# A change to a kernel

A Trainium2 kernel in Tile for eight cores. Each change is traced through the code before it is run; then its result is given, and at the end why.

## The reference

~~~python
import jax, jax.numpy as jnp
from jax import lax
import numpy as np
D_MODEL = 1024
BATCH = 1
SEQ = 512
DEPTH = 2
N_MIXERS = 2
CHUNK = 64
RMS_EPS = 1e-6
RWKV_HEAD = 64
RWKV_HEADS = D_MODEL // RWKV_HEAD
DECAY_LORA = max(32, int(round(1.8 * D_MODEL ** 0.5 / 32)) * 32)
A_LORA = max(32, int(round(1.8 * D_MODEL ** 0.5 / 32)) * 32)
GATE_LORA = max(32, int(round(0.6 * D_MODEL ** 0.8 / 32)) * 32)
GN_EPS = 64e-5
N_SHIFT_MIX = 6
SGU_BLOCK = 128
D_SGU = D_MODEL
SGU_GROUPS = 8
SGU_GROUP_DIM = D_SGU // SGU_GROUPS
LN_EPS = 1e-5
D_FF = -(-8 * D_MODEL // (3 * 256)) * 256
N_A = (DEPTH + 1) // N_MIXERS + (0 if N_MIXERS == 2 else 0)
N_B = DEPTH // N_MIXERS
kernel_name = "rwkv7_sgu_interleaved_sandwich_trunk"
def _rmsnorm(x, g):
    x32 = x.astype(jnp.float32)
    y = x32 * lax.rsqrt(jnp.mean(x32 * x32, axis=-1, keepdims=True) + RMS_EPS)
    return (y * g.astype(jnp.float32)).astype(x.dtype)
def _token_shift(x):
    return jnp.pad(x[:, :-1], ((0, 0), (1, 0), (0, 0)))
def _rwkv7_scan(r, w, k, v, a, b):
    B, T, H, N = r.shape
    def step(S, inp):
        r_t, w_t, k_t, v_t, a_t, b_t = inp
        sa = jnp.einsum('bhij,bhj->bhi', S, a_t)
        S = (S * w_t[:, :, None, :]
             + sa[..., None] * b_t[:, :, None, :]
             + v_t[..., None] * k_t[:, :, None, :])
        y = jnp.einsum('bhij,bhj->bhi', S, r_t)
        return S, y
    xs = tuple(jnp.moveaxis(t, 1, 0) for t in (r, w, k, v, a, b))
    S0 = jnp.zeros((B, H, N, N), jnp.float32)
    _, y = lax.scan(step, S0, xs)
    return jnp.moveaxis(y, 0, 1)
def _rwkv7_time_mix(x, mix, w_rkv, w0, w1, w2, a0, a1, a2, g1, g2,
                    k_k, k_a, r_k, gn_w, gn_b, w_o):
    B, T, D = x.shape
    H, N = RWKV_HEADS, RWKV_HEAD
    f32 = jnp.float32
    xx = _token_shift(x) - x
    xs = x[None] + xx[None] * mix[:, None, None, :]
    r, k, v = jnp.einsum('cbtd,cde->cbte', xs[:3], w_rkv)
    xw, xa, xg = xs[3], xs[4], xs[5]
    w_raw = (w0 + jnp.tanh(xw @ w1) @ w2).astype(f32)
    w_log = -jax.nn.softplus(-w_raw) - 0.5
    decay = jnp.exp(-jnp.exp(w_log))
    a = jax.nn.sigmoid(a0 + (xa @ a1) @ a2)
    g = jax.nn.sigmoid(xg @ g1) @ g2
    heads = lambda t: t.reshape(B, T, H, N).astype(f32)
    kk = heads(k * k_k)
    kk = kk / jnp.maximum(jnp.sqrt(jnp.sum(kk * kk, axis=-1, keepdims=True)), 1e-12)
    k = k * (1.0 + (a - 1.0) * k_a)
    r_h, k_h, v_h, a_h = heads(r), heads(k), heads(v), heads(a)
    y = _rwkv7_scan(r_h, decay.reshape(B, T, H, N), k_h, v_h, -kk, kk * a_h)
    mu = jnp.mean(y, axis=-1, keepdims=True)
    var = jnp.mean(jnp.square(y - mu), axis=-1, keepdims=True)
    y = (y - mu) * lax.rsqrt(var + GN_EPS)
    y = y * gn_w.reshape(H, N).astype(f32) + gn_b.reshape(H, N).astype(f32)
    y = y + jnp.sum(r_h * k_h * r_k.astype(f32), axis=-1, keepdims=True) * v_h
    y = y.reshape(B, T, D).astype(x.dtype)
    return (y * g) @ w_o
def _sgu_mixer(x, w_in, b_in, ln_w, ln_b, ws, bs, w_out):
    B, T, D = x.shape
    h = jax.nn.gelu(x @ w_in + b_in, approximate=False)
    u, v = jnp.split(h, 2, axis=-1)
    v32 = v.astype(jnp.float32)
    mu = jnp.mean(v32, axis=-1, keepdims=True)
    var = jnp.mean(jnp.square(v32 - mu), axis=-1, keepdims=True)
    v = ((v32 - mu) * lax.rsqrt(var + LN_EPS) * ln_w.astype(jnp.float32)
         + ln_b.astype(jnp.float32)).astype(x.dtype)
    n_blk = T // SGU_BLOCK
    vb = v.reshape(B, n_blk, SGU_BLOCK, SGU_GROUPS, SGU_GROUP_DIM)
    chunk_id = jnp.arange(SGU_BLOCK) // CHUNK
    mask = chunk_id[None, :] <= chunk_id[:, None]
    ws_m = jnp.where(mask[None], ws, jnp.zeros((), ws.dtype))
    s = jnp.einsum('gij,bnjgc->bnigc', ws_m, vb) + bs.T[None, None, :, :, None]
    s = s.reshape(B, T, D_SGU)
    return (u * s) @ w_out
def _swiglu(x, w_gate, w_up, w_down):
    return (jax.nn.silu(x @ w_gate) * (x @ w_up)) @ w_down
def setup_float32(seed: int = 0) -> dict:
    key = jax.random.key(0)
    ks = jax.random.split(key, 32)
    D = D_MODEL
    nrm = lambda k, shape, scale: jax.random.normal(k, shape, jnp.float32) * scale
    return {
        "x": nrm(ks[0], (BATCH, SEQ, D), 1.0),
        "norm_gains": 1.0 + nrm(ks[1], (DEPTH, 4, D), 0.1),
        "rwkv_mix": jax.random.uniform(ks[2], (N_A, N_SHIFT_MIX, D), jnp.float32),
        "rwkv_w_rkv": nrm(ks[3], (N_A, 3, D, D), D ** -0.5),
        "rwkv_w0": jax.random.uniform(ks[4], (N_A, D), jnp.float32, -6.5, -1.5),
        "rwkv_w1": nrm(ks[5], (N_A, D, DECAY_LORA), D ** -0.5),
        "rwkv_w2": nrm(ks[6], (N_A, DECAY_LORA, D), 0.5 * DECAY_LORA ** -0.5),
        "rwkv_a0": nrm(ks[7], (N_A, D), 0.1),
        "rwkv_a1": nrm(ks[8], (N_A, D, A_LORA), D ** -0.5),
        "rwkv_a2": nrm(ks[9], (N_A, A_LORA, D), 0.5 * A_LORA ** -0.5),
        "rwkv_g1": nrm(ks[10], (N_A, D, GATE_LORA), D ** -0.5),
        "rwkv_g2": nrm(ks[11], (N_A, GATE_LORA, D), GATE_LORA ** -0.5),
        "rwkv_k_k": 0.85 + nrm(ks[12], (N_A, D), 0.05),
        "rwkv_k_a": 1.0 + nrm(ks[13], (N_A, D), 0.05),
        "rwkv_r_k": -0.04 + nrm(ks[14], (N_A, RWKV_HEADS, RWKV_HEAD), 0.02),
        "rwkv_gn_w": 1.0 + nrm(ks[15], (N_A, D), 0.1),
        "rwkv_gn_b": nrm(ks[16], (N_A, D), 0.02),
        "rwkv_w_o": nrm(ks[17], (N_A, D, D), D ** -0.5),
        "sgu_w_in": nrm(ks[18], (N_B, D, 2 * D_SGU), D ** -0.5),
        "sgu_b_in": nrm(ks[19], (N_B, 2 * D_SGU), 0.02),
        "sgu_ln_w": 1.0 + nrm(ks[20], (N_B, D_SGU), 0.1),
        "sgu_ln_b": nrm(ks[21], (N_B, D_SGU), 0.02),
        "sgu_ws": nrm(ks[22], (N_B, SGU_GROUPS, SGU_BLOCK, SGU_BLOCK), SGU_BLOCK ** -0.5),
        "sgu_bs": 1.0 + nrm(ks[23], (N_B, SGU_GROUPS, SGU_BLOCK), 0.1),
        "sgu_w_out": nrm(ks[24], (N_B, D_SGU, D), D_SGU ** -0.5),
        "ffn_w_gate": nrm(ks[25], (DEPTH, D, D_FF), D ** -0.5),
        "ffn_w_up": nrm(ks[26], (DEPTH, D, D_FF), D ** -0.5),
        "ffn_w_down": nrm(ks[27], (DEPTH, D_FF, D), D_FF ** -0.5),
    }
def reference_float32(x, norm_gains,
              rwkv_mix, rwkv_w_rkv, rwkv_w0, rwkv_w1, rwkv_w2, rwkv_a0, rwkv_a1, rwkv_a2,
              rwkv_g1, rwkv_g2, rwkv_k_k, rwkv_k_a, rwkv_r_k, rwkv_gn_w, rwkv_gn_b, rwkv_w_o,
              sgu_w_in, sgu_b_in, sgu_ln_w, sgu_ln_b, sgu_ws, sgu_bs, sgu_w_out,
              ffn_w_gate, ffn_w_up, ffn_w_down):
    for i in range(DEPTH):
        j = i // N_MIXERS
        h = _rmsnorm(x, norm_gains[i, 0])
        if i % N_MIXERS == 0:
            h = _rwkv7_time_mix(h, rwkv_mix[j], rwkv_w_rkv[j], rwkv_w0[j], rwkv_w1[j],
                                rwkv_w2[j], rwkv_a0[j], rwkv_a1[j], rwkv_a2[j], rwkv_g1[j],
                                rwkv_g2[j], rwkv_k_k[j], rwkv_k_a[j], rwkv_r_k[j],
                                rwkv_gn_w[j], rwkv_gn_b[j], rwkv_w_o[j])
        else:
            h = _sgu_mixer(h, sgu_w_in[j], sgu_b_in[j], sgu_ln_w[j], sgu_ln_b[j],
                           sgu_ws[j], sgu_bs[j], sgu_w_out[j])
        x = x + _rmsnorm(h, norm_gains[i, 1])
        h = _rmsnorm(x, norm_gains[i, 2])
        h = _swiglu(h, ffn_w_gate[i], ffn_w_up[i], ffn_w_down[i])
        x = x + _rmsnorm(h, norm_gains[i, 3])
    return x
_drawn_inputs = setup_float32
def setup_float32(seed=0):
    import zlib
    import numpy as np
    out = dict(_drawn_inputs(seed))
    spreads = {}
    factors = {'rwkv_w1': 3.001,
     'rwkv_w2': 2.974,
     'rwkv_gn_b': 2.967,
     'sgu_b_in': 4.129,
     'sgu_ln_b': 7.808}
    for name, (base, spread) in spreads.items():
        noise = np.random.default_rng([zlib.crc32(name.encode()), seed]).standard_normal(out[name].shape)
        drawn = base * np.exp(spread * noise) if base else spread * noise
        out[name] = __import__('jax').numpy.asarray(drawn.astype(out[name].dtype))
    for name, factor in factors.items():
        out[name] = (out[name] * factor).astype(out[name].dtype)
    return out
def setup_inputs():
    return {k: jnp.asarray(v).astype(jnp.bfloat16) for k, v in setup_float32(0).items()}
def reference(**inputs):
    out = reference_float32(**{k: v.astype(jnp.float32) for k, v in inputs.items()})
    return jax.tree.map(lambda v: v.astype(jnp.bfloat16), out)
~~~

## The kernel

This version passes the check below. Parts that the changes do not touch are left out, as marked.

~~~python
import math
import ml_dtypes
import numpy as np
from concourse import mybir
import concourse.bass as bass
F32 = mybir.dt.float32
BF = mybir.dt.bfloat16
AF = mybir.ActivationFunctionType
OP = mybir.AluOpType
ALL = ("core_a", "core_b", "hbm")
GROUPS = [list(range(8))]
def input_shard_spec():
# ... lines 13 to 33 left out
def kernel(tc, ins, outs):
    nc = tc.nc
    out = outs[0]
    V, S, PE, PL, SP = nc.vector, nc.scalar, nc.tensor, nc.gpsimd, nc.sync
    LAM = math.exp(-0.5)
    from contextlib import ExitStack
    with tc.sbuf_pool(name="sb", bufs=1) as pool, tc.psum_pool(name="ps", bufs=8) as pp, ExitStack() as es:
# ... lines 41 to 43 left out
        def sb(shape, dt=BF, name=None, tag=None):
            cnt[0] += 1
            name = name or f"t{cnt[0]}"
            return cur[0].tile(shape, dt, name=name, tag=tag or name)
        def keep(shape, dt=BF, name=None):
            return pool.tile(shape, dt, name=name)
        def ps(shape=(128, 512), dt=F32):
            cnt[0] += 1
            return pp.tile(list(shape), dt, name=f"ps{cnt[0]}", tag="ps")
        LNE, SIG, SIL, GEL = "natural_log_exp_and_others", "sigmoid_and_others", "silu_and_others", "gelu_and_others"
        SETOF = {AF.Ln: LNE, AF.Exp: LNE, AF.Sigmoid: SIG, AF.Tanh: SIG, AF.Silu: SIL, AF.Gelu: GEL}
# ... lines 55 to 57 left out
        def table(name):
            p_ = S.preload_act_table_set(name)
            for q_ in tstate["last"] or []:
                nosync(p_, q_, "table order")
            tstate.update(set=name, last=[p_], pre=p_)
        def act(o, i, f, **kw):
            if f in SETOF and SETOF[f] != tstate["set"]:
                table(SETOF[f])
            r_ = S.activation(o, i, f, **kw)
            if f in SETOF:
                nosync(r_, tstate["pre"], "table set")
                tstate["last"].append(r_)
            return r_
        sched = {mybir.EngineType.PE, mybir.EngineType.Activation, mybir.EngineType.DVE, mybir.EngineType.Pool}
        with tc.manual_schedule(engines=sched):
            ones = keep([128, 128], name="ones")
            V.memset(ones[:], 1.0)
            ident = keep([128, 128], name="ident")
            PL.affine_select(ident[:], ones[:], pattern=[[1, 128]], compare_op=OP.is_equal, fill=0.0, base=0, channel_multiplier=-1)
            x_sb = sb([64, 1024], name="x_sb")
            SP.dma_start(x_sb[:], ins["x"][0])
# ... lines 79 to 81 left out
            table(LNE)
# ... lines 83 to 85 left out
            SP.dma_start(wl1[:], ins["rwkv_w1"][0].rearrange("(p k) e -> p k e", p=128))
            SP.dma_start(al1[:], ins["rwkv_a1"][0].rearrange("(p k) e -> p k e", p=128))
            SP.dma_start(gl1[:], ins["rwkv_g1"][0].rearrange("(p k) e -> p k e", p=128))
            wr = sb([128, 24, 128], name="wr")
            for c in (1, 2, 0):
                SP.dma_start(wr[:, c * 8:c * 8 + 8, :], ins["rwkv_w_rkv"][0, c].rearrange("(p k) e -> p k e", p=128))
            eps6 = keep([128, 1], F32, name="eps6")
# ... lines 93 to 100 left out
            ep = [sb([128, 4, 66], name=f"ep{g}") for g in range(2)]
            for g in range(2):
                V.memset(ep[g][:, :, 0:1], 1.0)
            zer = keep([128, 128], name="zer")
# ... lines 105 to 109 left out
            cen = sb([128, 128], name="cen")
            V.scalar_tensor_tensor(cen[:], blk[:], -1.0 / 64, ident[:], OP.mult, OP.add)
            nid = sb([128, 128], name="nid")
            V.tensor_scalar(nid[:], ident[:], -1.0, None, OP.mult)
# ... lines 114 to 118 left out
            epsl = keep([128, 1], F32, name="epsl")
            V.memset(epsl[:], 1e-5)
            kbias = sb([128, 1], F32, name="kbias")
            V.memset(kbias[:], 0.5 * 20 * math.log(2.0))
            tab = np.zeros((128, 10, 64), np.float32)
            t64 = np.arange(64)
            for li, b in enumerate([1, 2, 4, 8, 16, 32]):
# ... lines 126 to 132 stand in the diff
            tabd = nc.inline_tensor(np.ascontiguousarray(tab.reshape(128, 640).astype(ml_dtypes.bfloat16)))
            lvm = sb([128, 10, 64], name="lvm")
            SP.dma_start(lvm[:].rearrange("p a b -> p (a b)"), tabd[:])
            id64 = lvm[:, 9, :]
            for i, n in enumerate(["rwkv_w0", "rwkv_a0", "rwkv_k_k", "rwkv_k_a", "rwkv_gn_w", "rwkv_gn_b", "sgu_ln_w", "sgu_ln_b"]):
                SP.dma_start(vrow[i:i + 1, :], ins[n][:, :])
            SP.dma_start(vrow[8:9, :], ins["rwkv_r_k"].rearrange("o h n -> o (h n)"))
            wa2 = sb([128, 128], name="wa2")
            SP.dma_start(wa2[0:64, :], ins["rwkv_w2"][0])
            SP.dma_start(wa2[64:128, :], ins["rwkv_a2"][0])
            g2 = sb([128, 2, 128], name="g2")
            SP.dma_start(g2[:, 0, :], ins["rwkv_g2"][0, 0:128, :])
            SP.dma_start(g2[0:32, 1, :], ins["rwkv_g2"][0, 128:160, :])
# ... lines 146 to 151 stand in the diff
                sq = sb([128, 512])
                act(sq[:], z, AF.Square)
                return sq
            def rstd_of(sq):
                pm = ps([128, 64])
                for k in range(8):
                    PE.matmul(pm[:], lhsT=ones[:], rhs=sq[:, k * 64:(k + 1) * 64], start=(k == 0), stop=(k == 7))
                ln = sb([128, 64], F32)
                act(ln[:], pm[:], AF.Ln, bias=eps6[:], scale=1.0 / 1024)
                rs = sb([128, 64], F32)
                act(rs[:], ln[:], AF.Exp, scale=-0.5)
                return rs[:].unsqueeze(1).to_broadcast([128, 8, 64])
# ... lines 164 to 171 left out
            def postnorm(z, xT, i, n):
# ... lines 173 to 179 left out
                V.tensor_tensor(xn[:], t[:].rearrange("p k t -> p (k t)"), xT[:], OP.add)
                return xn
            def gather(dst, dst_all, src, pat):
                with tc.collective(replica_groups=GROUPS, shared_outs=[dst_all], sems=1) as cc:
                    (recv,) = cc.sems
                    inc = cc.remote_dma_broadcast_einops(dst, src, remote_sem=recv, repeat=pat)
                    cc.wait_inc(recv, inc, acquire=[dst_all])
            def a2a(dst, src, pat):
                with tc.collective(replica_groups=GROUPS, shared_outs=[dst], sems=1) as cc:
                    (recv,) = cc.sems
                    inc = cc.remote_dma_broadcast_einops(dst, src, remote_sem=recv, rearrange=pat)
                    cc.wait_inc(recv, inc, acquire=[dst])
            pc = ps([128, 8, 14], BF)
            for k in range(8):
                PE.transpose(pc[:, k, :], rows[:, k::8], ident[0:14, 0:14])
            px = ps([128, 512], BF)
            for k in range(8):
                PE.transpose(px[:, k * 64:(k + 1) * 64], x_sb[:, k::8], ident[0:64, 0:64])
            cols = keep([128, 8, 14], F32, name="cols")
            V.tensor_copy(cols[:], pc[:])
            def gain(i, n):
                return cols[:, :, i * 4 + n].unsqueeze(2).to_broadcast([128, 8, 64])
            mixB = sb([128, 6, 8, 64], name="mixB")
            for m in (1, 3, 4, 5, 0, 2):
                PL.tensor_copy(mixB[:, m], cols[:, :, 8 + m].unsqueeze(2).to_broadcast([128, 8, 64]))
            h0 = prenorm(px, 0, 0)
            table(SIG)
            def mix_of(eng, m):
                eng.tensor_tensor(um[m][:, :, 2:66], h0[:], mixB[:, m], OP.mult)
                eng.tensor_tensor(dm[m][:, :, 0:64], h0[:], um[m][:, :, 2:66], OP.subtract)
            xs, xa = {}, {}
            def xs_of(eng, m):
                mix_of(eng, m)
                xs[m] = sb([128, 8, 65], name=f"xs{m}")
                eng.tensor_tensor(xs[m][:], dm[m][:, :, 0:65], um[m][:, :, 1:66], OP.add)
                xa[m] = sb([128, 8, 8, 65], name=f"xa{m}")
            lh = sb([128, 3, 65], name="lh")
            lg = sb([128, 3, 8, 65], name="lg")
            V.memset(lh[:, 2, :], 0.0)
            xs_of(V, 1)
            for m in (3, 4, 5):
                mix_of(V, m)
            xs_of(V, 0)
# ... lines 223 to 228 stand in the diff
                    PE.matmul(pl[q:q + n, c, :], lhsT=wt[:, k, o:o + n], rhs=dm[m][:, k, 0:65], start=(k == 0), stop=False)
                    PE.matmul(pl[q:q + n, c, :], lhsT=wt[:, k, o:o + n], rhs=um[m][:, k, 1:66], start=False, stop=(k == 7))
            with tc.collective(replica_groups=GROUPS, shared_outs=[xa[1][:], lg[:], xa[0][:], xa[2][:]], sems=4) as cc:
                pend = []
                def send(dst, src, i, pat):
                    inc = cc.remote_dma_broadcast_einops(dst, src, remote_sem=cc.sems[i], repeat=pat)
                    pend.append((cc.sems[i], inc, dst))
                send(xa[1][:], xs[1][:], 0, "R p k t -> S p k R t")
                mix_of(PL, 2)
                PL.tensor_tensor(xs[2][:], dm[2][:, :, 0:65], um[2][:, :, 1:66], OP.add)
                act(lh[:, 0:2, :], pl[:, 0:2, :], AF.Copy)
                act(lh[0:32, 2, :], pl[0:32, 2, :], AF.Copy)
                send(lg[:], lh[:], 1, "R p c t -> S p c R t")
                send(xa[0][:], xs[0][:], 2, "R p k t -> S p k R t")
                send(xa[2][:], xs[2][:], 3, "R p k t -> S p k R t")
                for s_, inc, dst in pend:
                    cc.wait_inc(s_, inc, acquire=[dst])
            p = ps([128, 16], BF)
            PE.transpose(p[:], vrow[:], ident[0:16, 0:16])
            vc = keep([128, 16], F32, name="vc")
            act(vc[:], p[:], AF.Copy)
            w0, a0, k_k, k_a, gn_w, gn_b, ln_w, ln_b, r_k = [vc[:, i:i + 1] for i in range(9)]
            xT = keep([128, 512], F32, name="xT0")
            V.tensor_copy(xT[:], px[:])
            oka = sb([128, 1], F32, name="oka")
            V.tensor_scalar(oka[:], k_a, -1.0, 1.0, OP.mult, OP.add)
            blkrk = sb([128, 128], name="blkrk")
            V.tensor_scalar(blkrk[:], blk[:], r_k, None, OP.mult)
            def m3(m):
# ... lines 258 to 265 stand in the diff
                    PE.matmul(t[:], lhsT=wr[:, c * 8 + k, :], rhs=xa[c][:, k, 4 * g:4 * g + 4, 0:64], start=(k == 0), stop=(k == 7))
# ... lines 267 to 295 stand in the diff
                ssm[g] = sb([128, 256], F32)
# ... lines 297 to 310 stand in the diff
                rn[g] = sb([128, 256])
                act(rn[g][:], ssm[g][:], AF.Exp, scale=-0.5, bias=kbias[:])
                en[g] = sb([128, 256])
                act(en[g][:], cs[g][:], AF.Exp, scale=LAM)
                act(ep[g][:, :, 1:65], v3(cs[g][:]), AF.Exp, scale=-LAM)
                kk[g] = sb([128, 256])
                V.tensor_tensor(kk[g][:], kkr[g][:], rn[g][:], OP.mult)
                aen[g] = sb([128, 256])
                V.tensor_tensor(aen[g][:], ag[g][:], en[g][:], OP.mult)
                Bt[g] = sb([128, 4, 64])
# ... lines 321 to 498 stand in the diff
        def gate(t):
            PL.tensor_copy(t, lg[0:1, 0, 0, 0:1])
        gate(wo[0:1, 0, 0:1]); gate(wo[0:1, 2, 0:1]); gate(wo[0:1, 4, 0:1]); gate(wo[0:1, 6, 0:1])
        for i in range(1):
# ... lines 503 to 508 stand in the diff
            for wt, nm in ((wgt, "ffn_w_gate"), (wup, "ffn_w_up")):
                src = ins[nm][i].rearrange("(p k) e -> p k e", p=128)
                for q in range(2):
                    SP.dma_start(wt[i][:, 4 * q:4 * q + 4, :], src[:, 4 * q:4 * q + 4, :])
            d = ins["ffn_w_down"][i]
            SP.dma_start(wdn[i][:, 0:2, :], d[0:256, :].rearrange("(k p) e -> p k e", p=128))
            SP.dma_start(wdn[i][0:96, 2, :], d[256:352, :])
        load_ffn(0)
        wiu = keep([128, 8, 128], name="wiu")
        wiv = keep([128, 8, 128], name="wiv")
        gate(wiu[0:1, 0, 0:1]); gate(wiv[0:1, 0, 0:1])
        wiw = ins["sgu_w_in"][0].rearrange("(p k) e -> p k e", p=128)
        SP.dma_start(wiu[:], wiw[:, :, bass.ds(pid_s * 128, 128)])
        SP.dma_start(wiv[:], wiw[:, :, bass.ds(pid_s * 128 + 1024, 128)])
        bv = keep([1, 128], name="bv")
        SP.dma_start(bv[:], ins["sgu_b_in"][:, bass.ds(pid_s * 128 + 1024, 128)])
        ws_sb = keep([128, 128], name="ws_sb")
# ... lines 526 to 531 stand in the diff
        V.tensor_copy(bu[:], p[:])
        b_u = bu[:]
        wsT = keep([128, 128], name="wsT")
        p = ps([128, 128], BF)
        PE.transpose(p[:], ws_sb[:], ident[:])
        V.tensor_copy(wsT[:], p[:])
# ... lines 538 to 540 left out
        PE.matmul(prow[:], lhsT=ones[:, 0:1], rhs=wsT[:], start=True, stop=True)
        rsrow = keep([1, 128], name="rsrow")
        V.tensor_copy(rsrow[:], prow[:])
        lbrow = keep([1, 128], name="lbrow")
        SP.dma_start(lbrow[:], ins["sgu_ln_b"][:, :])
        PE.matmul(prs[:], lhsT=lbrow[:], rhs=rsrow[:], start=True, stop=False)
        PE.matmul(prs[:], lhsT=ones[0:1, :], rhs=bs_sb[:], start=False, stop=True)
        T2 = keep([128, 128], F32, name="T2")
# ... lines 549 to 561 stand in the diff
                for k in range(8):
                    PE.matmul(z[:, d * 64:(d + 1) * 64], lhsT=w[:, k, d::8], rhs=src[:, k, :], start=(k == 0), stop=(k == 7))
            return z
        def gather_h(h, nm):
            hgx = sb([128, 8, 512], name=nm, tag="hgx" if nm != "hs" else "hs")
            gather(hgx[:], hgx[:], h[:], "R p k t -> S p k (R t)")
            return hgx
        def ffn(i, xT):
# ... lines 570 to 575 stand in the diff
                for k in range(8):
                    PE.matmul(pg_[0:n, :], lhsT=wgt[i][:, k, o:o + n], rhs=hgx[:, k, :], start=(k == 0), stop=(k == 7))
                for k in range(8):
                    PE.matmul(pu_[0:n, :], lhsT=wup[i][:, k, o:o + n], rhs=hgx[:, k, :], start=(k == 0), stop=(k == 7))
                sl = sb([128, 512])
# ... lines 581 to 584 left out
            table(LNE)
            rec = []
            for hf in range(2):
                part = sb([128, 4, 512], name=f"part{i}_{hf}", tag=f"part{hf}")
                for d4 in range(4):
                    d = hf * 4 + d4
                    pd = ps()
                    for m, (ac, n) in enumerate(acts):
                        PE.matmul(pd[:], lhsT=wdn[i][0:n, m, d::8], rhs=ac[0:n, :], start=(m == 0), stop=(m == 2))
                    if d4 % 2 == 0:
                        V.tensor_copy(part[:, d4, :], pd[:])
                    else:
                        act(part[:, d4, :], pd[:], AF.Copy)
                rc = sb([128, 8, 4, 64], name=f"rec{i}_{hf}", tag=f"rec{hf}")
# ... lines 599 to 601 left out
            for hf in range(2):
                for r in range(8):
                    PE.matmul(z[:, hf * 256:(hf + 1) * 256], lhsT=ident[:], rhs=rec[hf][:, r].rearrange("p d t -> p (d t)"), start=(r == 0), stop=(r == 7))
# ... lines 605 to 609 left out
        table(GEL)
        hs_ = gather_h(h, "hs")
        pvt = [ps([128, 128]) for _ in range(4)]
        vg = sb([128, 4, 128], F32, name="vg")
        st = sb([128, 2, 4], F32, name="st")
        for t in range(4):
            for k in range(8):
                PE.matmul(pvt[t][:], lhsT=hs_[:, k, t * 128:(t + 1) * 128], rhs=wiv[:, k, :], start=(k == 0), stop=False)
            PE.matmul(pvt[t][:], lhsT=ones[0:1, :], rhs=bv[:], start=False, stop=True)
# ... lines 619 to 628 left out
        table(LNE)
        sm = sb([128, 8], F32)
        V.tensor_reduce(sm[:], stg[:].rearrange("p r e -> p e r"), mybir.AxisListType.X, OP.add)
# ... lines 632 to 639 left out
        act(rsl[:], var[:], AF.Exp, scale=-0.5)
# ... lines 641 to 646 left out
        V.scalar_tensor_tensor(sgt[:], psg[:], ln_w, T2[:].unsqueeze(1).to_broadcast([128, 4, 128]), OP.mult, OP.add)
# ... lines 648 to 651 left out
        z = out_proj(wout, ug2)
# ... lines 653 to 657 left out
        for k in range(8):
            PE.transpose(po[:, k * 128:(k + 1) * 128], xb[:, k * 64:(k + 1) * 64], ident[:])
# ... lines 660 to 663 left out
        SP.dma_start(out[0].rearrange("(r t) d -> t r d", t=64), og[:])
~~~

## The check

Each version is built for the chip and then run in the instruction-level simulator with its race detector on. The run must end, and the outputs must be finite and agree with the reference within bounds. A version can fail by a data race, a semaphore race, a deadlock, NaN or inf, wrong values, a read of memory that it has not written, or a refusal by the build. The simulator fills memory that was never written with NaN and refuses most reads of bytes that still belong to an earlier tile. Tile gives a tile its slot at its first write; tiles of one tag take their slots in the order in which the code first writes them, while other ready work may be reordered; a deadlock over slots is found when the kernel is built.

## Change 1, to the kernel above

~~~diff
--- before.py
+++ after.py
@@ -126,7 +126,7 @@
                 m_ = ((t64[:, None] // b) % 2 == 1) & (t64[None, :] // b == t64[:, None] // b - 1)
                 tab[:, li, :] = np.tile(m_, (2, 1))
             tab[:, 0, :] *= -1.0
-            tab[:, 6, :] = np.tile(tab[0:64, 0, :].T, (2, 1))
+            tab[:, 6, :] = -np.tile(tab[0:64, 0, :].T, (2, 1))
             tab[:, 7, :] = -np.tile(t64[:, None] < t64[None, :], (2, 1)).astype(np.float32)
             tab[:, 8, :] = np.tile(t64[:, None] <= t64[None, :], (2, 1))
             tab[:, 9, :] = np.tile(np.eye(64), (2, 1))
@@ -146,6 +146,12 @@
             pid_s = SP.partition_id()
             burow = keep([1, 128], name="burow")
             SP.dma_start(burow[:], ins["sgu_b_in"][:, bass.ds(pid_s * 128, 128)])
+            wz = sb([128, 512], name="wz")
+            PL.memset(wz[:], 0.0)
+            def warm(n):
+                pz_ = ps()
+                for _ in range(n):
+                    PE.matmul(pz_[:], lhsT=ones[:], rhs=wz[:], start=True, stop=True)
             def v3(ap):
                 return ap.rearrange("p (k t) -> p k t", t=64)
             def square_of(z):
@@ -223,6 +229,7 @@
             for m in (2,):
                 xs[m] = sb([128, 8, 65], name=f"xs{m}")
                 xa[m] = sb([128, 8, 8, 65], name=f"xa{m}")
+            warm(8)
             pl = ps([128, 3, 65])
             for wt, o, n, c, q, m in ((wl1, 0, 64, 0, 0, 3), (al1, 0, 64, 0, 64, 4), (gl1, 0, 128, 1, 0, 5), (gl1, 128, 32, 2, 0, 5)):
                 for k in range(8):
@@ -258,8 +265,8 @@
                 return m.unsqueeze(1).to_broadcast([128, 4, 64])
             HR = [slice(0, 64), slice(64, 128)]
             G2 = range(2)
-            def fix(t):
-                V.tensor_tensor(t[:, :, 1:8, 0], t[:, :, 1:8, 0], t[:, :, 0:7, 64], OP.add)
+            def fix(eng, t):
+                eng.tensor_tensor(t[:, :, 1:8, 0], t[:, :, 1:8, 0], t[:, :, 0:7, 64], OP.add)
             def proj(c, g):
                 t = ps([128, 256])
                 for k in range(8):
@@ -267,29 +274,34 @@
                 return t
             def f2(t):
                 return t.rearrange("p c t -> p (c t)")
-            pk, kkr, ksq = [None] * 2, [None] * 2, [None] * 2
-            fix(xa[1])
+            pk, kkr, ksq, ssm = ([None] * 2 for _ in range(4))
+            en, rn, kk, aen, At, Bt, ka, kp, Kt, rt, Rt, rk, pr, pv, vt = ([None] * 2 for _ in range(15))
+            sg = [sb([128, 256], F32) for g in G2]
+            ag = [sb([128, 256]) for g in G2]
+            cs = [sb([128, 256], F32) for g in G2]
+            def pairs(dst, lhs, rhs, start=True):
+                for c in range(4):
+                    for r in HR:
+                        PE.matmul(dst[r, c, :], lhsT=lhs(r, c), rhs=rhs(r, c), start=start, stop=True, skip_group_check=not start)
+            fix(V, xa[1])
             for g in G2:
                 pk[g] = proj(1, g)
+            fix(V, lg)
+            lw_ = sb([64, 8, 64], name="lw_")
+            act(lw_[:], lg[0:64, 0, :, 0:64], AF.Tanh)
+            for g in G2:
                 kkr[g] = sb([128, 256])
                 V.tensor_scalar(kkr[g][:], pk[g][:], k_k, None, OP.mult)
                 ksq[g] = sb([128, 256])
                 V.tensor_tensor(ksq[g][:], kkr[g][:], kkr[g][:], OP.mult)
-            fix(lg)
-            lw_ = sb([64, 8, 64], name="lw_")
-            act(lw_[:], lg[0:64, 0, :, 0:64], AF.Tanh)
             pw_, pa_ = ps(), ps()
             PE.matmul(pw_[:], lhsT=wa2[0:64, :], rhs=lw_[:], start=True, stop=True)
             PE.matmul(pa_[:], lhsT=wa2[64:128, :], rhs=lg[64:128, 0, :, 0:64], start=True, stop=True)
-            sg = [sb([128, 256], F32) for g in G2]
-            ag = [sb([128, 256]) for g in G2]
-            cs = [sb([128, 256], F32) for g in G2]
             for g in G2:
                 act(sg[g][:], pw_[:, g * 256:g * 256 + 256], AF.Sigmoid, bias=w0)
             for g in G2:
                 act(ag[g][:], pa_[:, g * 256:g * 256 + 256], AF.Sigmoid, bias=a0)
             table(LNE)
-            ssm = [None] * 2
             for g in G2:
                 pss = ps([128, 256])
                 PE.matmul(pss[:], lhsT=blk[:], rhs=ksq[g][:], start=True, stop=True)
@@ -297,14 +309,12 @@
                 V.tensor_scalar(ssm[g][:], pss[:], 1e-24, None, OP.max)
             for g in G2:
                 V.tensor_tensor_scan(cs[g][:], cmask[:], sg[g][:], 0.0, OP.mult, OP.add)
-            fix(xa[0])
-            en, rn, kk, aen, At, Bt, ka, kp, Kt, rt, Rt, rk = ([None] * 2 for _ in range(12))
-            pr = [None] * 2
             for g in G2:
                 ka[g] = sb([128, 256])
                 V.tensor_scalar(ka[g][:], ag[g][:], k_a, oka[:], OP.mult, OP.add)
                 kp[g] = sb([128, 256])
                 V.tensor_tensor(kp[g][:], pk[g][:], ka[g][:], OP.mult)
+            fix(PL, xa[0])
             for g in G2:
                 pr[g] = proj(0, g)
                 act(ssm[g][:], ssm[g][:], AF.Ln, scale=float(2 ** 20))
@@ -321,178 +331,189 @@
                 V.tensor_tensor(f2(Bt[g][:]), kk[g][:], aen[g][:], OP.mult)
                 At[g] = sb([128, 4, 64])
                 V.tensor_tensor(At[g][:], v3(kk[g][:]), ep[g][:, :, 0:64], OP.mult)
+            gh = sb([128, 2, 8, 64], name="gh")
             for g in G2:
                 rt[g] = sb([128, 256])
                 act(rt[g][:], pr[g][:], AF.Copy)
+            act(gh[:, 0], lg[:, 1, :, 0:64], AF.Sigmoid)
+            act(gh[0:32, 1], lg[0:32, 2, :, 0:64], AF.Sigmoid)
+            table(LNE)
             LT = [sb([128, 4, 64]) for g in G2]
-            X, XT, pX, pXT = ([None] * 2 for _ in range(4))
-            def pairs(dst, lhs, rhs, start=True):
-                for c in range(4):
-                    for r in HR:
-                        PE.matmul(dst[r, c, :], lhsT=lhs(r, c), rhs=rhs(r, c), start=start, stop=True, skip_group_check=not start)
-            for g in G2:
-                pL, pLT = ps([128, 4, 64]), ps([128, 4, 64])
-                pairs(pLT, lambda r, c: Bt[g][r, c, :], lambda r, c: At[g][r, c, :])
+            X, XT, pX, pXT, pLT, pz, Z = ([None] * 2 for _ in range(7))
+            dg, MT, QT, KD, VV, RA, RU, BD, PT = ([sb([128, 4, 64], name=f"{n}{g}") for g in G2]
+                                                  for n in ("dg", "MT", "QT", "KD", "VV", "RA", "RU", "BD", "PT"))
+            for g in G2:
+                pL, pLT[g] = ps([128, 4, 64]), ps([128, 4, 64])
+                pairs(pLT[g], lambda r, c: Bt[g][r, c, :], lambda r, c: At[g][r, c, :])
                 pairs(pL, lambda r, c: At[g][r, c, :], lambda r, c: Bt[g][r, c, :])
-                V.tensor_tensor(LT[g][:], pLT[:], m3(lvm[:, 7, :]), OP.mult)
+                V.tensor_tensor(LT[g][:], pLT[g][:], m3(lvm[:, 7, :]), OP.mult)
                 X[g] = sb([128, 4, 64], name=f"X0_{g}")
                 XT[g] = sb([128, 4, 64], name=f"XT0_{g}")
                 V.tensor_tensor(X[g][:], pL[:], m3(lvm[:, 0, :]), OP.mult)
-                V.tensor_tensor(XT[g][:], pLT[:], m3(lvm[:, 6, :]), OP.mult)
                 V.tensor_tensor(X[g][:], X[g][:], m3(id64), OP.add)
+                PL.tensor_tensor(dg[g][:], ep[g][:, :, 64:65].to_broadcast([128, 4, 64]), m3(id64), OP.mult)
+                V.tensor_tensor(XT[g][:], LT[g][:], m3(lvm[:, 6, :]), OP.mult)
                 V.tensor_tensor(XT[g][:], XT[g][:], m3(id64), OP.add)
-                pX[g], pXT[g] = ps([128, 4, 64]), ps([128, 4, 64])
-                PE.matmul(f2(pX[g][:]), lhsT=ident[:], rhs=f2(X[g][:]), start=True, stop=True, skip_group_check=True)
-                PE.matmul(f2(pXT[g][:]), lhsT=ident[:], rhs=f2(XT[g][:]), start=True, stop=True, skip_group_check=True)
-            def level(li, g):
-                pz = ps([128, 4, 64])
-                Z = sb([128, 4, 64], name=f"Z{li}_{g}")
-                Xo, XTo = X[g], XT[g]
-                pairs(pz, lambda r, c: LT[g][r, c, :], lambda r, c: Xo[r, c, :])
-                V.tensor_tensor(Z[:], pz[:], m3(lvm[:, li, :]), OP.mult)
-                if li < 5:
-                    pairs(pX[g], lambda r, c: XTo[r, c, :], lambda r, c: Z[r, c, :], start=False)
-                    X[g] = sb([128, 4, 64], name=f"X{li}_{g}")
-                    act(X[g][:], pX[g][:], AF.Copy)
-                pairs(pXT[g], lambda r, c: Z[r, c, :], lambda r, c: XTo[r, c, :], start=False)
-                XT[g] = sb([128, 4, 64], name=f"XT{li}_{g}")
-                act(XT[g][:], pXT[g][:], AF.Copy)
-            dg = [sb([128, 4, 64], name=f"dg{g}") for g in G2]
-            BP = [sb([128, 4, 2, 64], name=f"BP{g}") for g in G2]
-            RH = [sb([128, 4, 2, 64], name=f"RH{g}") for g in G2]
-            KD = [sb([128, 4, 64], name=f"KD{g}") for g in G2]
-            VV = [sb([128, 4, 64], name=f"VV{g}") for g in G2]
-            MT = [sb([128, 4, 64], name=f"MT{g}") for g in G2]
-            QT = [sb([128, 4, 64], name=f"QT{g}") for g in G2]
-            pv, vt = [None] * 2, [None] * 2
-            def fill0(g):
-                PL.tensor_tensor(dg[g][:], ep[g][:, :, 64:65].to_broadcast([128, 4, 64]), m3(id64), OP.mult)
+            fix(PL, xa[2])
+            def evac(dst, lhs, rhs, mask=None):
+                pt = ps([128, 4, 64])
+                pairs(pt, lhs, rhs)
+                if mask is None:
+                    act(dst[:], pt[:], AF.Copy)
+                else:
+                    V.tensor_tensor(dst[:], pt[:], m3(lvm[:, mask, :]), OP.mult)
+            def f_kr(g):
                 Kt[g] = sb([128, 4, 64])
                 V.tensor_tensor(f2(Kt[g][:]), kp[g][:], en[g][:], OP.mult)
                 Rt[g] = sb([128, 4, 64])
                 V.tensor_tensor(Rt[g][:], v3(rt[g][:]), ep[g][:, :, 1:65], OP.mult)
                 rk[g] = sb([128, 256])
                 PL.tensor_tensor(rk[g][:], rt[g][:], kp[g][:], OP.mult)
-                if g == 0:
-                    fix(xa[2])
+            def f_v(g):
                 pv[g] = proj(2, g)
                 vt[g] = sb([128, 4, 64])
                 act(f2(vt[g][:]), pv[g][:], AF.Copy)
-            def fill1(g):
-                pt = ps([128, 4, 64])
-                pairs(pt, lambda r, c: At[g][r, c, :], lambda r, c: nid[r, r])
-                act(RH[g][:, :, 0, :], pt[:], AF.Copy)
-                pm = ps([128, 4, 64])
-                pairs(pm, lambda r, c: Kt[g][r, c, :], lambda r, c: At[g][r, c, :])
-                V.tensor_tensor(MT[g][:], pm[:], m3(lvm[:, 7, :]), OP.mult)
-                pt = ps([128, 4, 64])
-                pairs(pt, lambda r, c: vt[g][r, c, :], lambda r, c: cen[r, r])
-                act(VV[g][:], pt[:], AF.Copy)
-            def fill2(g):
-                pt = ps([128, 4, 64])
-                pairs(pt, lambda r, c: Bt[g][r, c, :], lambda r, c: dg[g][r, c, :])
-                act(BP[g][:, :, 0, :], pt[:], AF.Copy)
-                pt = ps([128, 4, 64])
-                pairs(pt, lambda r, c: Bt[g][r, c, :], lambda r, c: Rt[g][r, c, :])
-                V.tensor_tensor(BP[g][:, :, 1, :], pt[:], m3(lvm[:, 8, :]), OP.mult)
-            def fill3(g):
-                pu = ps([128, 4, 64])
-                pairs(pu, lambda r, c: MT[g][r, c, :], lambda r, c: VV[g][r, c, :])
-                act(RH[g][:, :, 1, :], pu[:], AF.Copy)
-                pt = ps([128, 4, 64])
-                pairs(pt, lambda r, c: Kt[g][r, c, :], lambda r, c: dg[g][r, c, :])
-                act(KD[g][:], pt[:], AF.Copy)
-            def fill4(g):
-                pt = ps([128, 4, 64])
-                pairs(pt, lambda r, c: Kt[g][r, c, :], lambda r, c: Rt[g][r, c, :])
-                V.tensor_tensor(QT[g][:], pt[:], m3(lvm[:, 8, :]), OP.mult)
-            for li, fill in zip(range(1, 6), (fill0, fill1, fill2, fill3, fill4)):
+            def f_ra(g):
+                evac(RA[g], lambda r, c: At[g][r, c, :], lambda r, c: nid[r, r])
+            def f_mt(g):
+                evac(MT[g], lambda r, c: Kt[g][r, c, :], lambda r, c: At[g][r, c, :], 7)
+            def f_vv(g):
+                evac(VV[g], lambda r, c: vt[g][r, c, :], lambda r, c: cen[r, r])
+            def f_bd(g):
+                evac(BD[g], lambda r, c: Bt[g][r, c, :], lambda r, c: dg[g][r, c, :])
+            def f_kd(g):
+                evac(KD[g], lambda r, c: Kt[g][r, c, :], lambda r, c: dg[g][r, c, :])
+            def f_pt(g):
+                evac(PT[g], lambda r, c: Bt[g][r, c, :], lambda r, c: Rt[g][r, c, :], 8)
+            def f_qt(g):
+                evac(QT[g], lambda r, c: Kt[g][r, c, :], lambda r, c: Rt[g][r, c, :], 8)
+            def f_ru(g):
+                evac(RU[g], lambda r, c: MT[g][r, c, :], lambda r, c: VV[g][r, c, :])
+            gg = sb([128, 512])
+            gb = sb([128, 512])
+            gw = sb([128, 512])
+            def f_gg(g):
+                pg = ps([128, 256])
+                o = slice(g * 256, g * 256 + 256)
+                PE.matmul(pg[:], lhsT=g2[:, 0, :], rhs=gh[:, 0, 4 * g:4 * g + 4, :], start=True, stop=False)
+                PE.matmul(pg[:], lhsT=g2[0:32, 1, :], rhs=gh[0:32, 1, 4 * g:4 * g + 4, :], start=False, stop=True)
+                act(gg[:, o], pg[:], AF.Copy)
+            def f_gb(g):
+                pb = ps([128, 256])
+                o = slice(g * 256, g * 256 + 256)
+                PE.matmul(pb[:], lhsT=blkrk[:], rhs=rk[g][:], start=True, stop=True)
+                V.tensor_tensor(gb[:, o], pb[:], f2(vt[g][:]), OP.mult)
+                PL.tensor_scalar(gb[:, o], gb[:, o], gn_b, None, OP.add)
+                PL.tensor_tensor(gb[:, o], gb[:, o], gg[:, o], OP.mult)
+                PL.tensor_scalar(gw[:, o], gg[:, o], gn_w, None, OP.mult)
+            fills = {1: ([f_kr, f_ra], [f_v]), 2: ([f_mt, f_gg], [f_kd, f_pt]), 3: ([f_vv], [f_bd, f_gb]), 4: ([f_ru], [f_qt]), 5: ([], [])}
+            for li in range(1, 6):
                 for g in G2:
-                    level(li, g)
-                    fill(g)
+                    pz[g] = ps([128, 4, 64])
+                    Z[g] = sb([128, 4, 64], name=f"Z{li}_{g}")
+                    pairs(pz[g], lambda r, c: LT[g][r, c, :], lambda r, c: X[g][r, c, :])
+                    if li == 1:
+                        pX[g], pXT[g] = ps([128, 4, 64]), ps([128, 4, 64])
+                        PE.matmul(f2(pX[g][:]), lhsT=ident[:], rhs=f2(X[g][:]), start=True, stop=True, skip_group_check=True)
+                        PE.matmul(f2(pXT[g][:]), lhsT=ident[:], rhs=f2(XT[g][:]), start=True, stop=True, skip_group_check=True)
+                for g in G2:
+                    V.tensor_tensor(Z[g][:], pz[g][:], m3(lvm[:, li, :]), OP.mult)
+                for f in fills[li][0]:
+                    for g in G2:
+                        f(g)
+                for g in G2:
+                    XTo = XT[g]
+                    if li < 5:
+                        pairs(pX[g], lambda r, c: XTo[r, c, :], lambda r, c: Z[g][r, c, :], start=False)
+                        X[g] = sb([128, 4, 64], name=f"X{li}_{g}")
+                        act(X[g][:], pX[g][:], AF.Copy)
+                    pairs(pXT[g], lambda r, c: Z[g][r, c, :], lambda r, c: XTo[r, c, :], start=False)
+                    XT[g] = sb([128, 4, 64], name=f"XT{li}_{g}")
+                    act(XT[g][:], pXT[g][:], AF.Copy)
+                for f in fills[li][1]:
+                    for g in G2:
+                        f(g)
             PhT = sb([128, 8, 64], name="PhT")
             GT = sb([128, 8, 64], name="GT")
             pS = ps([128, 7, 64])
-            pY = [None] * 2
+            pY, W, U = [None] * 2, [None] * 2, [None] * 2
+            acc = dict(start=False, skip_group_check=True)
             PE.matmul(pS[:, 0:4, :], lhsT=zer[:], rhs=cmask[:], start=True, stop=True, skip_group_check=True)
             PE.matmul(pS[:, 4:7, :], lhsT=zer[:], rhs=cmask[:, 0:192], start=True, stop=True, skip_group_check=True)
-            for g in G2:
-                pwu = ps([128, 4, 128])
-                pairs(pwu, lambda r, c: XT[g][r, c, :], lambda r, c: RH[g][r, c, :, :])
-                wu = sb([128, 4, 2, 64], name=f"WU{g}")
-                act(wu[:, :, 0, :], pwu[:, :, 0:64], AF.Copy)
-                V.tensor_copy(wu[:, :, 1, :], pwu[:, :, 64:128])
-                pp2 = ps([128, 4, 128])
-                pairs(pp2, lambda r, c: wu[r, c, 0, :], lambda r, c: BP[g][r, c, :, :])
+            for c in range(7):
+                for r in HR:
+                    PE.matmul(pS[r, c, :], lhsT=KD[c // 4][r, c % 4, :], rhs=VV[c // 4][r, c % 4, :], stop=False, **acc)
+            pwW = [ps([128, 4, 64]) for g in G2]
+            pwU = [ps([128, 4, 64]) for g in G2]
+            for g in G2:
+                pairs(pwU[g], lambda r, c: XT[g][r, c, :], lambda r, c: RU[g][r, c, :])
+                pairs(pwW[g], lambda r, c: XT[g][r, c, :], lambda r, c: RA[g][r, c, :])
+                W[g] = sb([128, 4, 64], name=f"W{g}")
+                U[g] = sb([128, 4, 64], name=f"U{g}")
+                V.tensor_copy(U[g][:], pwU[g][:])
+                act(W[g][:], pwW[g][:], AF.Copy)
+            for g in G2:
                 gs = slice(g * 4, g * 4 + 4)
-                V.tensor_tensor(PhT[:, gs, :], pp2[:, :, 0:64], dg[g][:], OP.add)
-                V.tensor_tensor(GT[:, gs, :], pp2[:, :, 64:128], Rt[g][:], OP.add)
+                for c in range(4):
+                    for r in HR:
+                        if g * 4 + c < 7:
+                            PE.matmul(pS[r, g * 4 + c, :], lhsT=BD[g][r, c, :], rhs=U[g][r, c, :], stop=(g + c == 0), **acc)
+                pPh = ps([128, 4, 64])
+                pairs(pPh, lambda r, c: W[g][r, c, :], lambda r, c: BD[g][r, c, :])
+                V.tensor_tensor(PhT[:, gs, :], pPh[:], dg[g][:], OP.add)
+            for g in G2:
+                gs = slice(g * 4, g * 4 + 4)
+                pG = ps([128, 4, 64])
+                pairs(pG, lambda r, c: W[g][r, c, :], lambda r, c: PT[g][r, c, :])
+                V.tensor_tensor(GT[:, gs, :], pG[:], Rt[g][:], OP.add)
+            for g in G2:
                 pY[g] = ps([128, 4, 64])
                 PE.matmul(f2(pY[g][:]), lhsT=zer[:], rhs=cmask[:], start=True, stop=True, skip_group_check=True)
+            def y_local(g):
                 for c in range(4):
-                    cc_ = g * 4 + c
                     for r in HR:
-                        if cc_ < 7:
-                            PE.matmul(pS[r, cc_, :], lhsT=BP[g][r, c, 0, :], rhs=wu[r, c, 1, :], start=False, stop=False, skip_group_check=True)
-                            PE.matmul(pS[r, cc_, :], lhsT=KD[g][r, c, :], rhs=VV[g][r, c, :], start=False, stop=(cc_ == 0), skip_group_check=True)
-                for c in range(4):
-                    cc_ = g * 4 + c
-                    for r in HR:
-                        PE.matmul(pY[g][r, c, :], lhsT=wu[r, c, 1, :], rhs=BP[g][r, c, 1, :], start=False, stop=False, skip_group_check=True)
-                        PE.matmul(pY[g][r, c, :], lhsT=VV[g][r, c, :], rhs=QT[g][r, c, :], start=False, stop=(cc_ == 0), skip_group_check=True)
-            gh = sb([128, 2, 8, 64], name="gh")
-            for c, n in ((0, 128), (1, 32)):
-                ge = sb([128, 8, 64], F32, name=f"ge{c}")
-                act(ge[0:n], lg[0:n, 1 + c, :, 0:64], AF.Exp, scale=-1.0)
-                PL.tensor_scalar(ge[0:n], ge[0:n], 1.0, None, OP.add)
-                with nc.allow_low_precision("sigmoid of the gate"):
-                    V.reciprocal(gh[0:n, c], ge[0:n])
-            pg = ps()
-            PE.matmul(pg[:], lhsT=g2[:, 0, :], rhs=gh[:, 0], start=True, stop=False)
-            PE.matmul(pg[:], lhsT=g2[0:32, 1, :], rhs=gh[0:32, 1], start=False, stop=True)
-            gg = sb([128, 512])
-            act(gg[:], pg[:], AF.Copy)
-            pb = ps()
-            gb = sb([128, 512])
-            for g in G2:
-                o = slice(g * 256, g * 256 + 256)
-                PE.matmul(pb[:, o], lhsT=blkrk[:], rhs=rk[g][:], start=True, stop=True)
-                V.tensor_tensor(gb[:, o], pb[:, o], f2(vt[g][:]), OP.mult)
-            V.scalar_tensor_tensor(gb[:], gb[:], gn_b, gg[:], OP.add, OP.mult)
-            gw = sb([128, 512])
-            V.tensor_scalar(gw[:], gg[:], gn_w, None, OP.mult)
+                        PE.matmul(pY[g][r, c, :], lhsT=U[g][r, c, :], rhs=PT[g][r, c, :], stop=False, **acc)
+                        PE.matmul(pY[g][r, c, :], lhsT=VV[g][r, c, :], rhs=QT[g][r, c, :], stop=(g + c == 0), **acc)
             ST = sb([128, 7, 64], name="ST")
             y4 = sb([128, 512], name="y4")
-            def finish(g):
+            yt, rsv = [None] * 2, [None] * 2
+            def norm_a(g):
                 o = slice(g * 256, g * 256 + 256)
                 pYf = f2(pY[g][:])
                 ysq = sb([128, 256])
                 act(ysq[:], pYf, AF.Square)
-                yt = sb([128, 256])
-                V.tensor_tensor(yt[:], pYf, gw[:, o], OP.mult)
                 pvar = ps([128, 256])
                 PE.matmul(pvar[:], lhsT=blk[:], rhs=ysq[:], start=True, stop=True)
                 lnv = sb([128, 256], F32)
                 act(lnv[:], pvar[:], AF.Ln, bias=epsg[:], scale=1.0 / 64)
-                rsv = sb([128, 256])
-                act(rsv[:], lnv[:], AF.Exp, scale=-0.5)
-                V.tensor_tensor(yt[:], yt[:], rsv[:], OP.mult)
-                V.tensor_tensor(y4[:, o], yt[:], gb[:, o], OP.add)
+                rsv[g] = sb([128, 256])
+                act(rsv[g][:], lnv[:], AF.Exp, scale=-0.5)
+                yt[g] = sb([128, 256])
+                V.tensor_tensor(yt[g][:], pYf, gw[:, o], OP.mult)
+            def norm_b(g):
+                o = slice(g * 256, g * 256 + 256)
+                V.tensor_tensor(yt[g][:], yt[g][:], rsv[g][:], OP.mult)
+                V.tensor_tensor(y4[:, o], yt[g][:], gb[:, o], OP.add)
             for c in range(7):
                 V.tensor_copy(ST[:, c, :], pS[:, c, :])
                 for r in HR:
                     if c < 6:
-                        PE.matmul(pS[r, c + 1, :], lhsT=PhT[r, c + 1, :], rhs=ST[r, c, :], start=False, stop=True, skip_group_check=True)
+                        PE.matmul(pS[r, c + 1, :], lhsT=PhT[r, c + 1, :], rhs=ST[r, c, :], stop=True, **acc)
                 for r in HR:
-                    PE.matmul(pY[(c + 1) // 4][r, (c + 1) % 4, :], lhsT=ST[r, c, :], rhs=GT[r, c + 1, :], start=False, stop=True, skip_group_check=True)
+                    PE.matmul(pY[(c + 1) // 4][r, (c + 1) % 4, :], lhsT=ST[r, c, :], rhs=GT[r, c + 1, :], stop=True, **acc)
+                if c < 2:
+                    y_local(c)
                 if c == 4:
-                    finish(0)
-            finish(1)
+                    norm_a(0)
+            norm_a(1)
+            norm_b(0)
+            norm_b(1)
             yg = keep([128, 8, 64], name="yg")
             a2a(yg[:], y4[:], "R p (S t) -> S p R t")
         wo = keep([128, 8, 1024], name="wo")
         wov = ins["rwkv_w_o"][0].rearrange("(k p) e -> p k e", p=128)
         wu_ = ins["sgu_w_out"][0].rearrange("(k p) e -> p k e", p=128)
+        wout = keep([128, 8, 1024], name="wout")
         wgt = [keep([128, 8, 352], name=f"wg{i}") for i in range(1)]
         wup = [keep([128, 8, 352], name=f"wu{i}") for i in range(1)]
         wdn = [keep([128, 3, 1024], name=f"wd{i}") for i in range(1)]
@@ -503,6 +524,8 @@
             for t in (wgt[i], wup[i]):
                 gate(t[0:1, 0, 0:1]); gate(t[0:1, 4, 0:1])
             gate(wdn[i][0:1, 0, 0:1]); gate(wdn[i][0:1, 2, 0:1])
+        for q in range(4):
+            gate(wout[0:1, 2 * q, 0:1])
         for q in range(4):
             SP.dma_start(wo[:, 2 * q:2 * q + 2, :], wov[:, 2 * q:2 * q + 2, :])
         def load_ffn(i):
@@ -526,6 +549,8 @@
         SP.dma_start(ws_sb[:], ins["sgu_ws"][0, 0])
         bs_sb = keep([1, 128], name="bs_sb")
         SP.dma_start(bs_sb[:], ins["sgu_bs"][0])
+        for q in range(4):
+            SP.dma_start(wout[:, 2 * q:2 * q + 2, :], wu_[:, 2 * q:2 * q + 2, :])
         p = ps([128, 1], BF)
         PE.transpose(p[:], burow[:], ident[0:1, 0:1])
         bu = keep([128, 1], F32, name="bu")
@@ -549,13 +574,9 @@
         V.tensor_copy(T2[:], prs[:])
         phase.close()
         cur[0] = es.enter_context(tc.sbuf_pool(name="phB", bufs=1, reuse_waits="tile"))
-        wout = sb([128, 8, 1024], name="wout")
-        for q in range(4):
-            SP.dma_start(wout[:, 2 * q:2 * q + 2, :], wu_[:, 2 * q:2 * q + 2, :])
         wgt.append(sb([128, 8, 352], name="wg1"))
         wup.append(sb([128, 8, 352], name="wu1"))
         wdn.append(sb([128, 3, 1024], name="wd1"))
-        load_ffn(1)
         def out_proj(w, src):
             z = ps()
             for d in range(8):
@@ -570,6 +591,13 @@
             h = prenorm(xT, i, 2)
             table(SIL)
             hgx = gather_h(h, f"hf{i}")
+            if i == 0:
+                for t in (wgt[1], wup[1]):
+                    for q in (0, 4):
+                        PL.tensor_copy(t[0:1, q, 0:1], hgx[0:1, 0, 0:1])
+                for q in (0, 2):
+                    PL.tensor_copy(wdn[1][0:1, q, 0:1], hgx[0:1, 0, 0:1])
+                load_ffn(1)
             acts = []
             for m, (o, n) in enumerate(((0, 128), (128, 128), (256, 96))):
                 pg_, pu_ = ps(), ps()
~~~

### Trace

1. Hunks in order.
 - `tab[:, 6]` changes sign.
 - `wz` (1 KiB) and `warm` are added; `warm(8)` takes one "ps" bank.
 - `fix` takes an engine; xa[0] and xa[2] go to Pool.
 - The projection block is reordered and name lists move up.
 - The gate's exp/reciprocal becomes `AF.Sigmoid` into `gh`.
 - XT reads LT instead of PSUM.
 - Levels are interleaved over g with `fills`. BP, RH and WU split into BD, PT, RA, RU, W, U.
 - pS and pY sums are reordered; `finish` splits into `norm_a` and `norm_b`.
 - `wout` moves to the long-lived pool with Pool gates.
 - `load_ffn(1)` moves into `ffn(0)` behind gates on `hgx`.

2. Table 6. Slot 0 is -m, so the old slot 6 was -m^T and the new one is +m^T. `LT` is `pLT` times slot 7, which is -1 where row < col. m has the column one below the row, so m^T lies wholly at row < col. LT times m^T is therefore -pLT·m^T, the old XT. Slot 6 has no other printed reader.

3. `warm(8)`. `wz` is filled by `PL.memset` and `ones` by V, both earlier. Eight matmuls use `start=True` on one bank that nobody reads. Output is 512 fp32, one bank. Live around it are px and then pl, far from 8.

4. Projection block. `fix(V, xa[1])` precedes `proj(1, g)`. `fix(V, lg)` precedes the `lw_` tanh and the `pa_` matmul. `fix(PL, xa[0])` precedes `proj(0, g)`, and `fix(PL, xa[2])` precedes `f_v`. All operands are SBUF, so Pool is allowed. Different engines touch different tiles, and Tile orders each fix with its readers. The list counts 4, 15, 7 and 9 match their names.

5. Activation tables. `act(gh...)` sees the state at LNE after en and ep, so `table(SIG)` is issued, then both Sigmoids, then `table(LNE)`. `gh[0:32, 1]` is what the second g2 matmul reads, so no unwritten partition of gh enters. The later Ln and Exp in `norm_a` find LNE. `lh[:, 2]` was cleared by `V.memset(lh[:, 2, :], 0.0)` before sending.

6. Do the banks run out? The engines of `sched` follow code order, so the count in code order decides.
 - From the projections to the levels: pk0, pk1, pw_, pa_, then pss, then pr, then pL and pLT. Without any release this is 12 tiles, but sigmoid, ssm, kp and rt release the first 8 of them.
 - li=1: pz0, pX0, pXT0, pz1, pX1, pXT1 is 6. Z releases the pz pair; `f_ra` needs 2 and `f_v` 2, each evacuated inside its own fill.
 - li=3: four long-lived banks plus pz pair is 6, then vv, bd and gb one at a time.
 - li=5: only pXT is written, and it then falls free.
 - After: pS, two pwW, two pwU is 5; pPh and pG are transient; pY adds 2; pvar 1.
 Every needed release has its last reader earlier in the code, so no cycle over slots forms.

7. Fill dependencies. Kt, Rt, rk come from `f_kr` at li=1. MT at 2 uses Kt and At. KD and PT at 2 use dg, Kt, Rt. VV at 3 uses vt from li=1. RU at 4 uses MT and VV. `gb` at 3 uses rk, vt, and gg from li=2. Each precedes its reader. Lambdas run inside `pairs` immediately, so late binding of g and XTo is harmless.

8. Level arithmetic. First trip: `pz = LT^T X0`, then pX and pXT are seeded through ident with `start=True`, and products accumulate. X is replaced only after pz is issued, and `XTo = XT[g]` keeps the old transpose for both products. At li=5 X is skipped. This equals the old `level`.

9. Written bits in pS. The second zero matmul, on columns 4:7, clears the bits of columns 0:4 too, since the Trainium skill's PSUM page gives the bank as zero region. The data there are 0; the first KD·VV product overwrites and BD·U then adds. Upper and lower halves lie in different quadrants. The sum holds.

10. pY. It is zeroed whole with the bits set. Trip c=0: ST·GT goes to pY[0] column 1, then `y_local(0)` adds all four columns. Trip c=1: column 2, then `y_local(1)`. c=2 fills column 3; `norm_a(0)` runs at c=4. c=3..6 fill pY[1]. All contributions precede the readers.

11. Does an open group hurt? pY[0] column 1 now receives `stop=True` first and ends with `stop=False`. The PSUM page says last_mm acts like 0x0 with no observable effect, and `skip_group_check=True` is on every one of those matmuls through `acc`. Values are complete; a builder complaint is not shown by any line.

12. Tail. W from RA and U from RU equal the halves of the old pwu; PhT, GT and pS use BD and PT as BP halves did. `gb = (pb·vt + gn_b)·gg` is the old expression with one more bf16 rounding. Pool reads only gb and gg, both SBUF. Reads of pY by ACT and V fall in one bank; Tile serializes a same-bank pair of two engines within one tile.

13. Space. Growth in phase A is `wout` 16384 + wz 1024 - ge 4096 = 13312 B; the split tiles balance BP, RH and WU (6 KiB each way). Visible long-lived tiles come to about 67200 B. Phase A comes to about 136900 B with um, dm and prenorm temporaries estimated. The sum is about 204100 of about 212800 B. Some allocations (lines 93 to 100, 105 to 109, 114 to 118, 173 to 179) are left out, so the total cannot be fully formed; it is tight but shows no overflow.

14. Moved loads. Four gates write `wout` rows 0, 2, 4, 6, and the four DMAs cover them, each ordered after its gate by overlap. `out_proj(wout, ug2)` comes much later. `load_ffn(1)` runs with i=1 after wgt[1], wup[1], wdn[1] exist. The gates wait for hgx, the SP loads wait for the gates, and nothing that hgx needs waits for those loads. ffn(1) reads the same tiles.

15. Weighing. No printed line gives a certain fault. The riskiest new access is the accumulation of `y_local(0)` after ST·GT in pY[0] column 1, closed by the zero matmul that sets the bits and by `acc`. Remaining doubt is the SBUF total with `wout` long-lived. The forecast is a pass.

Verdict before the run: it passes the check (chance of passing: 79 in 100).

### Result

The version passed the check.

## Why change 1 passed

A near version gave wrong values:

~~~text
AssertionError: relative error 7.048214e-02 > 2e-2
assert 0.07048213641794329 < 0.02
~~~

From that version to this one:

~~~diff
--- before.py
+++ after.py
@@ -127,5 +127,5 @@
                 tab[:, li, :] = np.tile(m_, (2, 1))
             tab[:, 0, :] *= -1.0
-            tab[:, 6, :] = np.tile(tab[0:64, 0, :].T, (2, 1))
+            tab[:, 6, :] = -np.tile(tab[0:64, 0, :].T, (2, 1))
             tab[:, 7, :] = -np.tile(t64[:, None] < t64[None, :], (2, 1)).astype(np.float32)
             tab[:, 8, :] = np.tile(t64[:, None] <= t64[None, :], (2, 1))
~~~

The change could most easily have broken at the seed of the inverse: `X` and `XT` must be transposes of each other. `X[g]` starts as `pL` times slot 0, which is minus the mask (row odd, column one below it), plus `id64`. `XT[g]` now starts as `LT[g]` times slot 6, and `LT[g]` already carries the minus of slot 7 (-1 where row < column). Slot 6 must therefore be positive for `XT` to equal the identity minus the masked `pLT`. `tab[:, 6, :] = -np.tile(tab[0:64, 0, :].T, (2, 1))` flips the negated slot 0 and gives that.

The near version differs in this line alone. There the two minus signs cancel, and `XT` starts as the identity plus the masked `pLT`. `pXT` is seeded with it through `ident`, it serves as an operand at every level, and it ends in `pwW` and `pwU`, so `W` and `U` are wrong but finite. That fits the message: relative error 7.048214e-02 > 2e-2.

In the kernel before the change the same slot 6 was right, because `XT` was formed from `pLT` straight from PSUM, without slot 7's sign. The rule comes from the code alone.

On a chip. No chip run of this version is shown, and a pass in the simulator leaves that open.

The trace in hindsight. The forecast was right. Step 2 decided it: it carries the sign through slots 0, 6 and 7 and finds the product equal to the old `XT`, which is the one point the near version breaks.

These statements are false, none decisive. Step 6, "li=5: only pXT is written": the `pz` pair is written at li=5 too, as at every level, and is released by `Z`. Step 12, "Pool reads only gb and gg": the Pool instructions in `f_gb` also read `gn_b` and `gn_w`, columns of `vc`, which is in SBUF too. Step 13, "Visible long-lived tiles come to about 67200 B": the printed `keep` tiles add to about 61000 B. Step 13's phase A figure rested on estimates for left-out lines.

The pass settles step 11's doubt about a builder complaint over `stop` order and step 13's doubt about space.

To carry over. When a masked product is rebuilt from an operand that already holds a signed mask, multiply the signs of both masks and compare with the partner matrix it must be the transpose of.
